# A change to a kernel

A Trainium2 kernel in raw Bass. Each change is traced through the code before it is run; then its result is given, and at the end why.

## The inputs

From the reference program:

~~~python
D_MODEL = 1024
BATCH = 1
SEQ = 2048
DEPTH = 1
DEC_BATCH = 1
DEC_SEQ = 32
PAST_LEN = 4096
CHUNK = 64
HEAD_DIM = 64
N_HEADS = 8
N_KV_HEADS = 2
GROUP = N_HEADS // N_KV_HEADS
ATTN_WIDTH = N_HEADS * HEAD_DIM
KV_WIDTH = N_KV_HEADS * HEAD_DIM
CONV_WIDTH = D_MODEL // 2
MIX_WIDTH = ATTN_WIDTH + CONV_WIDTH
IN_COLS = ATTN_WIDTH + 2 * KV_WIDTH + 2 * CONV_WIDTH
WINDOW = 128
WINDOW_CHUNKS = WINDOW // CHUNK
ROT_DIM = HEAD_DIM // 4
ROPE_THETA = 500000.0
ATTN_SCALE = HEAD_DIM ** -0.5
CONV_K = 31
FFN_CONV_K = 3
D_FF = 2816
PLE_DIM = 256
LN_EPS = 1e-5
DEEPNORM_ALPHA = (2.0 * DEPTH) ** 0.25
DEEPNORM_BETA = (8.0 * DEPTH) ** -0.25
kernel_name = 'hybrid_streaming_conformer_swa_step'
_drawn_inputs = setup_inputs
def setup_inputs(seed: int = 0) -> dict:
    key = jax.random.key(seed)
    ks = jax.random.split(key, 26)
    def nrm(k, shape, scale):
        return jax.random.normal(k, shape, jnp.float32) * scale
    return {
        'x_prompt': nrm(ks[0], (BATCH, SEQ, D_MODEL), 1.0),
        'x_sample': nrm(ks[1], (DEC_BATCH, DEC_SEQ, D_MODEL), 1.0),
        'p_prompt': nrm(ks[2], (DEPTH, BATCH, SEQ, PLE_DIM), 1.0),
        'p_sample': nrm(ks[3], (DEPTH, DEC_BATCH, DEC_SEQ, PLE_DIM), 1.0),
        'cache_attn_k': nrm(ks[4], (DEPTH, DEC_BATCH, WINDOW, N_KV_HEADS, HEAD_DIM), 1.0),
        'cache_attn_v': nrm(ks[5], (DEPTH, DEC_BATCH, WINDOW, N_KV_HEADS, HEAD_DIM), 1.0),
        'state_conv': nrm(ks[6], (DEPTH, DEC_BATCH, CONV_K - 1, CONV_WIDTH), 0.5),
        'state_ffn_conv': nrm(ks[7], (DEPTH, DEC_BATCH, FFN_CONV_K - 1, 2 * D_FF), 1.0),
        'w_in': nrm(ks[8], (DEPTH, D_MODEL, IN_COLS), D_MODEL ** -0.5),
        'attn_sinks': nrm(ks[9], (DEPTH, N_HEADS), 0.5),
        'conv_dw_w': nrm(ks[10], (DEPTH, CONV_K, CONV_WIDTH), CONV_K ** -0.5),
        'conv_dw_b': nrm(ks[11], (DEPTH, CONV_WIDTH), 0.02),
        'conv_ln_g': 1.0 + nrm(ks[12], (DEPTH, CONV_WIDTH), 0.02),
        'conv_ln_b': nrm(ks[13], (DEPTH, CONV_WIDTH), 0.02),
        'w_out': nrm(ks[14], (DEPTH, MIX_WIDTH, D_MODEL), MIX_WIDTH ** -0.5 * DEEPNORM_BETA),
        'ln1_g': 1.0 + nrm(ks[15], (DEPTH, D_MODEL), 0.02),
        'ln1_b': nrm(ks[16], (DEPTH, D_MODEL), 0.02),
        'w_up': nrm(ks[17], (DEPTH, D_MODEL, 2 * D_FF), D_MODEL ** -0.5),
        'ffn_dw_w': nrm(ks[18], (DEPTH, FFN_CONV_K, 2 * D_FF), FFN_CONV_K ** -0.5),
        'ffn_dw_b': nrm(ks[19], (DEPTH, 2 * D_FF), 0.02),
        'w_down': nrm(ks[20], (DEPTH, D_FF, D_MODEL), D_FF ** -0.5 * DEEPNORM_BETA),
        'ln2_g': 1.0 + nrm(ks[21], (DEPTH, D_MODEL), 0.02),
        'ln2_b': nrm(ks[22], (DEPTH, D_MODEL), 0.02),
        'w_pe': nrm(ks[23], (DEPTH, PLE_DIM, D_MODEL), PLE_DIM ** -0.5 * DEEPNORM_BETA),
        'w_pg': nrm(ks[24], (DEPTH, D_MODEL, D_MODEL), D_MODEL ** -0.5),
        'b_pg': nrm(ks[25], (DEPTH, D_MODEL), 0.02),
    }
def setup_inputs(seed=0):
    import zlib
    import numpy as np
    out = dict(_drawn_inputs(seed))
    spreads = {}
    factors = {'attn_sinks': 32.859,
     'conv_dw_b': 6.604,
     'conv_ln_g': 21.598,
     'conv_ln_b': 21.584,
     'ln1_g': 2.805,
     'ln1_b': 2.827,
     'ffn_dw_b': 7.32,
     'ln2_g': 7.561,
     'ln2_b': 7.76,
     'b_pg': 64.0}
    for name, (base, spread) in spreads.items():
        noise = np.random.default_rng([zlib.crc32(name.encode()), seed]).standard_normal(out[name].shape)
        drawn = base * np.exp(spread * noise) if base else spread * noise
        out[name] = jnp.asarray(drawn.astype(out[name].dtype))
    for name, factor in factors.items():
        out[name] = (out[name] * factor).astype(out[name].dtype)
    return out
~~~

## The kernel

This version passes the check below. Parts that the changes do not touch are left out, as marked.

~~~python
import numpy as np
import concourse.bass as bass
from concourse import mybir
F32 = mybir.dt.float32
F32R = mybir.dt.float32r
ALU = mybir.AluOpType
ACT = mybir.ActivationFunctionType
AX = mybir.AxisListType
P = 128
D_MODEL, SEQ, DEC, PAST = 1024, 2048, 32, 4096
CHUNK, HD, N_HEADS, N_KV, WINDOW = 64, 64, 8, 2, 128
ROT, THETA = HD // 4, 500000.0
ATTN_W, KV_W, CONV_W = N_HEADS * HD, N_KV * HD, D_MODEL // 2
CONV_K, FFN_K, D_FF, PLE = 31, 3, 2816, 256
EPS, ALPHA, SCALE = 1e-5, 2.0 ** 0.25, HD ** -0.5
TOKENS = SEQ + DEC
KB = D_MODEL // P
HB = ATTN_W // P
FB = D_FF // P
PB = PLE // P
HALO, FHALO = CONV_K - 1, FFN_K - 1
NEG = -1e30
LENS = [384, 448, 448, 448, 320]
NT = len(LENS)
LAST = NT - 1
STARTS = [sum(LENS[:t]) for t in range(NT)]
GAP = LENS[LAST]
SMP = GAP + FHALO
WIDTH = LENS[:LAST] + [SMP + DEC]
WM = max(WIDTH)
COLS = SEQ + FHALO + DEC
K_CACHE = CHUNK + GAP
K_SMP = K_CACHE + CHUNK
K_COLS = max(CHUNK + WM, K_SMP + DEC)
G_STATE = HALO + GAP
G_SMP = G_STATE + HALO
G_END = G_SMP + DEC
G_COLS = HALO + WM
UNITS = [-(-n // P) for n in LENS[:LAST]] + [-(-LENS[LAST] // P) + 1]
# ... lines 40 to 44 left out
PARAM_COLS = _at
GLU = list(range(2 * HB))
KVQ = list(range(2 * HB, 2 * HB + 2 + HB))
IN_K, IN_V, IN_Q = 2 * HB, 2 * HB + 1, 2 * HB + 2
LATE = [IN_K] + list(range(IN_Q, IN_Q + HB))
N_IN = IN_Q + HB
PARTS = [list(range(0, 8)), list(range(8, 16)), list(range(16, FB))]
PANEL = {"in": 0, "out": N_IN, "pg": N_IN + KB, "u": N_IN + 2 * KB, "d": N_IN + 2 * KB + 2 * FB,
         "pe": N_IN + 2 * KB + 2 * FB + 3 * KB}
PANELS = PANEL["pe"] + KB
MAIN = ("in", "out", "u", "d", "pg", "pe")
MB, WS, RS, FS, XS = 5, 4, 3, 9, 2
CONV_BANK, AUX = 5, 6
X1_LOW_BEHIND, ATT_LOW_BEHIND = (6, 10), 2 * N_IN - 1 - len(LATE) + WS - 1
RUNNING = (("ln1", 0), ("ln1", LAST))
SPREAD = (("ln2", LAST - 1),)
def plan():
    out = []
    def stage(*what):
        out.append(what)
# ... lines 65 to 88 left out
    def first_taps(n):
        while n and left:
            c, k = left[0]
            if k == 31:
                stage("conv_in", 0, c)
            m = min(n, k)
            stage("taps", 0, c, m)
            left[0][1] -= m
            n -= m
            if not left[0][1]:
                left.pop(0)
    def beside(steps):
        for what in steps:
            if type(what) is int:
                first_taps(what)
            else:
                stage(*what)
    ahead = {10: [("vt", 0)], 11: [("scores", 0, 0), 1]}
    after = {1: [6], 2: [7], 3: [("x_split", 1, 0), 7], 4: [2], 5: [9], 6: [2], 7: [("x_split", 1, 1), 2], 8: [2],
             10: [3], 11: [4, ("divide", 0, 0)], 12: [7]}
# ... lines 109 to 114 left out
    after = {0: [10, ("conv_add", 0, 0), ("conv_add", 0, 1), 9], 1: [("table", 1), 1], 2: [("divide", 0, 1), 4], 3: [11],
             4: [("conv_add", 0, 2), 6], 5: [1], 6: [("divide", 0, 2), 4], 7: [1000, ("conv_add", 0, 3)]}
# ... lines 117 to 212 left out
PLAN = plan()
ORDER = [e for e in PLAN if e[0] in MAIN]
NUM = {e: n for n, e in enumerate(ORDER)}
PIECED = (("cln", 0), ("ln2", LAST))
HALVES = 4
LN_NO = {e[1:]: n for n, e in enumerate([e for e in PLAN if e[0] == "tree"])}
LAST_NO = LN_NO["ln2", LAST]
LAST_ACT = 5
PIECES = [slice(k, k + 2) for k in range(0, KB, 2)]
GROUPS = len(ORDER)
assert len(NUM) == GROUPS == NT * PANELS
def cast_behind(n):
    return min(n + (WS - 1 if n < 6 else WS if n < 8 else WS + 1), GROUPS)
SUM_NO = {e: n for n, e in enumerate([e for e in LN_NO if e not in PIECED])}
assert LN_NO["cln", 0] == 0
def signals(n):
    return sum(HB if e == ("cln", 0) else len(pieces(*e)) for e in list(LN_NO)[:n])
def ready_before(t):
    return sum(len(pieces("ln1", i)) for i in range(t))
def pieces(name, t):
    return PIECES if (name, t) in RUNNING + SPREAD else [slice(0, HB if name == "cln" else KB)]
END = signals(LAST_NO)
def panel_of(e):
    return PANEL[e[0]] + (e[2] * KB + e[3] if e[0] == "d" else e[2])
def blocks_in(e):
    return len(PARTS[e[2]]) if e[0] == "d" else PB if e[0] == "pe" else KB
def f_slot(t, j):
    return (t * (FB + PB) + j) % FS
def unit_no(t, u):
    return sum(UNITS[:t]) + u
class Chain:
    def __init__(self, eng, sem):
        self.eng, self.sem, self.n = eng, sem, 0
    def step(self, ins):
        ins.then_inc(self.sem, 1)
        self.n += 1
    def wait(self):
        self.eng.wait_ge(self.sem, self.n)
def build(nc, I, O):
    sem = nc.alloc_semaphore
    at = [-(-nc.sbuf_base // 32) * 32]
    def place(name, cols, dt=F32, offset=None):
        size = int(np.prod(cols)) * 4
        if offset is None:
            offset = at[0]
            at[0] += -(-size // 32) * 32
        return nc.alloc_sbuf_tensor_at(name, [P, *cols], dt, offset=offset)
# ... lines 260 to 264 left out
    a_lo, a_raw = [], []
# ... lines 266 to 269 left out
    res = place("res", [KB, WM])
# ... lines 271 to 279 left out
    x1_raw = place("x1_raw", [KB, WM], F32, offset=f_base)
    g_in = place("g_in", [HB, G_COLS])
    gate = place("gate", [2, WM])
    acc = place("acc", [2, WM])
    u_base = at[0]
    u_out = place("u_out", [2, 2, WM])
    turned = place("turned", [2, WM], offset=u_base)
    xres = place("xres", [XS, WM])
    cos = place("cos", [WM])
    sin = place("sin", [WM])
    sq_base = at[0]
    sq = place("sq", [KB, WM])
    prob = place("prob", [N_HEADS, P], offset=sq_base)
    prob_t = place("prob_t", [N_HEADS, P], offset=sq_base + N_HEADS * P * 4)
    v_tok = place("v_tok", [8, P], offset=sq_base + 2 * N_HEADS * P * 4)
    small_base = sq_base + (2 * N_HEADS + 8) * P * 4
    smx, smax, snm, ssk, ssum, sesk, sden, sinv = (
        place(name, [N_HEADS], offset=small_base + 32 * n)
        for n, name in enumerate(("smx", "smax", "snm", "ssk", "ssum", "sesk", "sden", "sinv")))
    assert (2 * N_HEADS + 8) * P + 8 * N_HEADS <= KB * WM
    par = place("par", [PARAM_COLS])
    u_state = place("u_state", [2 * FB, FHALO])
    u_last = place("u_last", [2, 2 * FB, FHALO])
    ident = place("ident", [P])
    mean8 = place("mean8", [P])
    mean4 = place("mean4", [P])
    u_prev = place("u_prev", [2, 2 * FB, FHALO])
    zero = place("zero", [HB, FHALO])
    eps = place("eps", [1])
    spare = place("spare", [1])
    assert at[0] <= nc.sbuf_usable_end, (at[0], nc.sbuf_usable_end)
    ps = nc.alloc_psum_tensor("ps", [P, 8, 512], F32)
    def prm(name, k=0):
        return par[:, PARAMS[name] + k:PARAMS[name] + k + 1]
    pe_main = sem("pe_main")
    raw_in = [sem(f"raw_in{k}") for k in range(RS)]
    w_hi_done, w_lo_done = sem("w_hi_done"), sem("w_lo_done")
    first_hi, first_lo = sem("first_hi"), sem("first_lo")
    const_in, const_set, zero_set, state_in, cache_in = (
        sem(n) for n in ("const_in", "const_set", "zero_set", "state_in", "cache_in"))
# ... lines 320 to 322 left out
    table_in = sem("table_in")
    xres_in = [sem(f"xres_in{k}") for k in range(XS)]
    p_in, p_hi, p_lo = sem("p_in"), sem("p_hi"), sem("p_lo")
    gate_done, glu_done, qk_done, v_done = (sem(n) for n in ("gate_done", "glu_done", "qk_done", "v_done"))
    conv_in, conv_read, conv_done, halo_done = sem("conv_in"), sem("conv_read"), sem("conv_done"), sem("halo_done")
    z_done, down_done, sig_done, ple_done, ple_added = (
        sem(n) for n in ("z_done", "down_done", "sig_done", "ple_done", "ple_added"))
    tap0_done, taps_done, silu_done, prod_done, f_hi_done, f_lo_done, kept_done = (
        sem(n) for n in ("tap0_done", "taps_done", "silu_done", "prod_done", "f_hi_done", "f_lo_done", "kept_done"))
    sum_done, mean_done, centred, sq_done, sqsum_done, var_done, std_done, scaled, affine_done = (
        sem(n) for n in ("sum_done", "mean_done", "centred", "sq_done", "sqsum_done", "var_done", "std_done", "scaled",
                         "affine_done"))
    hi_done, h_ready, mix_lo, att_hi, att_lo = (
        sem(n) for n in ("hi_done", "h_ready", "mix_lo", "att_hi", "att_lo"))
    vt_done, vtok_done, mask_set, s_done, neg_max, exp_done, prob_done, turn_done, probt_done, o_done, att_done = (
        sem(n) for n in ("vt_done", "vtok_done", "mask_set", "s_done", "neg_max", "exp_done", "prob_done", "turn_done",
                         "probt_done", "o_done", "att_done"))
    end_act, end_dve = sem("end_act"), sem("end_dve")
    last_summed, last_paired = sem("last_summed"), sem("last_paired")
    cln_weighted, cln_sigmoid_done = sem("cln_weighted"), sem("cln_sigmoid_done")
    dve_step, act_step = sem("dve_step"), sem("act_step")
    y_out, rows_out, cache_out = sem("y_out"), sem("rows_out"), sem("cache_out")
    CONSTS = 3
    low = [e[1:] for e in PLAN if e[0] == "lo"]
    hi_no = {e: sum(HB if f == ("cln", 0) else len(pieces(*f)) for f in low[:n]) for n, e in enumerate(low)}
    def bank(e):
        return NUM[e] % MB
    def computed(eng, e):
        eng.wait_ge(pe_main, NUM[e] + 1)
    def last_in(t):
        return max((e for e in ORDER if e[0:2] == ("in", t)), key=NUM.get)
    def taken(eng, e):
        kind, t, k = e[0:3]
# ... lines 356 to 374 left out
    def prompt_and_sample(t, prompt_at, sample_at):
        return [(0, prompt_at, LENS[t])] + ([(SMP, sample_at, DEC)] if t == LAST else [])
    def windows(t):
        return [(CHUNK * c, P) for c in range(LENS[t] // CHUNK)] + ([(K_CACHE, CHUNK + DEC)] if t == LAST else [])
    def unit(t, u):
        smp = t == LAST and u == UNITS[t] - 1
        return (DEC, CHUNK + DEC, True) if smp else (min(P, LENS[t] - u * P), P, False)
    def ln_of(name, t):
        w = WIDTH[t]
        if name == "cln":
            return a_raw[1][:, :, 0:w], a_hi[:, HB:KB, 0:w], a_lo[1][:, :, 0:w], HB, w
        if name == "ln1":
            return h_raw[:, :, 0:w], h_hi[:, :, 0:w], h_lo[:, :, 0:w], KB, w
        return res[:, :, 0:w], None, None, KB, w
    with nc.Block() as block:
        @block.sync
        def _(sp):
# ... lines 392 to 432 left out
            for half in range(2):
# ... lines 434 to 437 left out
                for tok, c, cnt in prompt_and_sample(LAST, STARTS[LAST], SEQ)[:1 if half else 2]:
                    sp.dma_start(y[:, b, c:c + cnt], res[:, b, tok:tok + cnt]).then_inc(y_out, 16)
            sp.wait_ge(rows_out, 7 * 16)
            sp.wait_ge(cache_out, 2 * 16)
            sp.wait_ge(y_out, 16 * (NT + 3))
        @block.gpsimd
        def _(pool):
            pool.memset(zero[:], 0.0).then_inc(zero_set, 1)
            pool.memset(k_ext[:, 0, 0:CHUNK], 0.0)
            pool.memset(v_ext[:, 0, 0:CHUNK], 0.0)
            pool.memset(g_in[:, :, 0:HALO], 0.0)
            pool.memset(mean8[:], 1.0 / D_MODEL)
            pool.memset(mean4[:], 1.0 / CONV_W)
            pool.memset(eps[:], EPS).then_inc(const_set, 1)
            for n, e in enumerate(ORDER):
                w = blocks_in(e) * P
                pool.wait_ge(w_hi_done if n else first_hi, n + 1)
                for half, c in enumerate((slice(0, w // 2), slice(w // 2, w))):
                    if n == 0 and half:
                        pool.wait_ge(w_hi_done, 1)
                    ins = pool.tensor_tensor(w_lo[:, n % WS, c], w_raw[:, n % RS, c], w_hi[:, n % WS, c].bitcast(F32),
                                             ALU.subtract)
                    if n == 0 and half == 0:
                        ins.then_inc(first_lo, 1)
                ins.then_inc(w_lo_done, 1)
                for half, panel in enumerate(X1_LOW_BEHIND):
                    if n == panel:
                        pool.wait_ge(x_hi, 3 + half)
                        for b in range(HB * half, HB * half + HB):
                            pool.tensor_tensor(f_lo[:, b, 0:WIDTH[1]], x1_raw[:, b, 0:WIDTH[1]],
                                               f_hi[:, b, 0:WIDTH[1]].bitcast(F32), ALU.subtract).then_inc(x1_lo, 1)
                if n == ATT_LOW_BEHIND:
                    pool.wait_ge(att_hi, 1)
                    for b in range(HB):
                        pool.tensor_tensor(a_lo[0][:, b, 0:WIDTH[0]], a_raw[0][:, b, 0:WIDTH[0]],
                                           a_hi[:, b, 0:WIDTH[0]].bitcast(F32), ALU.subtract).then_inc(att0_lo, 1)
        @block.tensor
        def _(pe):
            def ready(e):
# ... lines 477 to 486 left out
                elif kind == "u" and k == 0:
                    pe.wait_ge(h_ready, ready_before(t) + (1 if ("ln1", t) in RUNNING else len(pieces("ln1", t))))
                elif kind == "d" and e[3] == 0:
                    pe.wait_ge(f_lo_done, t * FB + PARTS[k][-1] + 1)
                elif kind == "pe" and k == 0:
                    pe.wait_ge(p_lo, t + 1)
            def operands(e):
                kind, t, k = e[0:3]
                w = WIDTH[t]
                if kind in ("d", "pe"):
                    js = [f_slot(t, j) for j in (PARTS[k] if kind == "d" else range(FB, FB + PB))]
                    return [(f_hi[:, s, 0:w], f_lo[:, s, 0:w]) for s in js], w
                if kind == "in" and t == 1:
                    return [(f_hi[:, b, 0:w], f_lo[:, b, 0:w]) for b in range(KB)], w
                if kind in ("in", "out"):
                    return [(a_hi[:, b, 0:w], a_lo[b // HB][:, b % HB, 0:w]) for b in range(KB)], w
                return [(h_hi[:, b, 0:w], h_lo[:, b, 0:w]) for b in range(KB)], w
            def out_half(m):
                e = ("out", 0, m)
                n = NUM[e]
                pe.wait_ge(w_lo_done, n + 1)
                taken(pe, ORDER[n - MB])
                xs, w = operands(e)
                for k in range(HB):
                    if m == 0:
                        pe.wait_ge(att0_lo, k + 1)
                    multiply(n, k, xs[k], ps[:, n % MB, 0:w], k == 0, False)
            def multiply(n, k, x, out, first, last):
                sl, c, (hi, lo) = n % WS, slice(k * P, k * P + P), x
                pe.matmul(out, w_hi[:, sl, c], hi, start=first, stop=False)
                pe.matmul(out, w_hi[:, sl, c], lo, start=False, stop=False)
                return pe.matmul(out, w_lo[:, sl, c], hi, start=False, stop=last)
            def group(e):
# ... lines 520 to 528 left out
                for k in range(done, len(xs)):
# ... lines 530 to 532 left out
                    if e == ("out", 0, 0):
                        pe.wait_ge(mix_lo, k - HB + 1)
                    if e[0] == "u" and e[2] == 0 and ("ln1", e[1]) in RUNNING and k % 2 == 0:
                        pe.wait_ge(h_ready, ready_before(e[1]) + k // 2 + 1)
                    mm = multiply(n, k, xs[k], out, k == 0, k == len(xs) - 1)
                mm.then_inc(pe_main, 1)
            def values_by_token(t):
                pe.wait_ge(v_done, t + 1)
                if t == LAST:
                    pe.wait_ge(cache_in, 32)
                if t == 0:
                    pe.wait_ge(const_in, 16 * CONSTS)
                    pe.wait_ge(const_set, 1)
                else:
                    before = LN_NO["ln2", t - 2] if t >= 2 else LN_NO["ln1", 0]
                    pe.wait_ge(scaled, signals(before + 1))
                for n, (c, keys) in enumerate(windows(t)):
                    mm = pe.transpose(ps[0:keys, AUX + n // 4, n % 4 * P:n % 4 * P + P], v_ext[:, t % 2, c:c + keys], ident[:])
                mm.then_inc(vt_done, 1)
            def scores(t, u):
                rows, keys, smp = unit(t, u)
                first = t == 0 and u == 0
                if u == 0:
                    pe.wait_ge(qk_done, (t + 1) * (1 + HB))
                    pe.wait_ge(vtok_done, t + 1)
# ... lines 558 to 561 left out
                for h in range(HB):
                    for kv in range(N_KV):
# ... lines 564 to 568 left out
                        for ab in range(rows // CHUNK):
                            none = CHUNK if first and ab == 0 else 0
                            c = u * P + ab * CHUNK
                            mm = pe.matmul(ps[CHUNK * ab:CHUNK * ab + CHUNK, AUX + kv, h * P + none:(h + 1) * P],
                                           q[r, h, c:c + CHUNK], k_ext[r, t % 2, c + none:c + P],
                                           start=True, stop=True)
                mm.then_inc(s_done, 1)
            def turn(t, u):
                rows, keys, smp = unit(t, u)
                pe.wait_ge(prob_done, unit_no(t, u) + 1)
                for h in range(N_HEADS):
                    mm = pe.transpose(ps[0:keys, AUX + h // HB, h % HB * P:h % HB * P + rows], prob[0:rows, h, 0:keys],
                                      ident[0:rows, 0:rows])
                mm.then_inc(turn_done, 1)
            def mixed(t, u):
                rows, keys, smp = unit(t, u)
                n = min(rows, CHUNK)
                window = LENS[t] // CHUNK if smp else 2 * u
                pe.wait_ge(probt_done, unit_no(t, u) + 1)
                for kv in range(N_KV):
                    for ab in range(rows // n):
                        mm = pe.matmul(ps[HD * kv:HD * kv + HD, AUX, ab * HB * CHUNK:ab * HB * CHUNK + HB * n],
                                       v_tok[0:keys, window + ab, HD * kv:HD * kv + HD],
                                       prob_t[0:keys, HB * kv:HB * kv + HB, CHUNK * ab:CHUNK * ab + n],
                                       start=True, stop=True)
                mm.then_inc(o_done, 1)
            def mean(name, t, done, arrived, b):
                ones = mean4 if name == "cln" else mean8
                pe.wait_ge(arrived, SUM_NO[name, t] + 1)
                pe.matmul(ps[:, b, 0:WIDTH[t]], ones[:], sq[:, 0, 0:WIDTH[t]], start=True, stop=True).then_inc(done, 1)
            def first_mean(lo, hi):
                w = WIDTH[0]
                if lo == 0:
                    pe.wait_ge(att_done, unit_no(0, UNITS[0]))
                pe.wait_ge(conv_done, hi)
                for c in range(lo, hi):
                    mm = pe.matmul(ps[:, AUX, 0:w], mean4[:], a_raw[1][:, c, 0:w], start=c == 0, stop=c == HB - 1)
                if hi == HB:
                    mm.then_inc(mean_done, 1)
            def first_variance():
                w = WIDTH[0]
                for c in range(HB):
                    pe.wait_ge(sq_done, c + 1)
                    mm = pe.matmul(ps[:, AUX + 1, 0:w], mean4[:], sq[:, c, 0:w], start=c == 0, stop=c == HB - 1)
                mm.then_inc(var_done, 1)
            def last_mean():
                w = WIDTH[LAST]
                pe.wait_ge(scaled, END)
                pe.wait_ge(last_summed, 1)
                pe.matmul(ps[:, AUX, 0:w], mean8[:], sq[:, 0, 0:w], start=True, stop=False)
                pe.wait_ge(down_done, (LAST * 3 + 3) * KB)
                pe.matmul(ps[:, AUX, 0:w], mean8[:], res[:, KB - 1, 0:w], start=False, stop=True).then_inc(mean_done, 1)
            def last_variance():
                w = WIDTH[LAST]
                for n in range(len(PIECES)):
                    if n == 0:
                        pe.wait_ge(sq_done, END + 1)
                    else:
                        pe.wait_ge(last_paired, n)
                    for k in ((0, 1) if n == 0 else (2 * n,)):
                        mm = pe.matmul(ps[:, AUX + 1, 0:w], mean8[:], sq[:, k, 0:w], start=k == 0, stop=k == KB - 2)
                mm.then_inc(var_done, 1)
            for e in PLAN:
                if e[0] in MAIN:
                    group(e)
                elif e[0] == "out_half":
                    out_half(e[1])
                elif e[0] == "first_mean":
                    first_mean(*e[1:])
                elif e[0] == "first_norm":
                    first_variance()
                elif e[0] == "last_mean":
                    last_mean()
# ... lines 642 to 656 left out
        def _(act):
            steps = Chain(act, act_step)
            def cast(n):
                w = blocks_in(ORDER[n]) * P
                act.wait_ge(raw_in[n % RS], 16 * (n // RS + 1))
                if n >= WS:
                    act.wait_ge(pe_main, n - WS + 1)
                act.copy(w_hi[:, n % WS, 0:w], w_raw[:, n % RS, 0:w]).then_inc(w_hi_done, 1)
            def load_x(t):
                src = I["xT"].rearrange("(b p) t -> p b t", p=P)[:, :, STARTS[t]:STARTS[t] + WIDTH[t]]
                if t:
                    computed(act, ("out", t - 1, KB - 1))
                for k in range(2):
                    act.dma_start(a_raw[k][:, :, 0:WIDTH[t]], src[:, HB * k:HB * k + HB]).then_inc(x_in[k], 16)
                if t == LAST:
                    act.wait_ge(halo_done, LAST * HB)
                    act.dma_start(g_in[:, :, G_STATE:G_SMP], I["g_state"]).then_inc(state_in, 16)
                    act.wait_ge(att_done, unit_no(LAST - 1, 0))
                    act.dma_start(k_ext[:, t % 2, K_CACHE:K_SMP], I["kc"][:, WINDOW - CHUNK:]).then_inc(cache_in, 16)
                    act.dma_start(v_ext[:, t % 2, K_CACHE:K_SMP], I["vc"][:, WINDOW - CHUNK:]).then_inc(cache_in, 16)
            def split_x(t, *halves):
                w = WIDTH[t]
                if t == 1:
                    for k in halves:
                        act.wait_ge(x1_in[k], 16)
                        b = slice(HB * k, HB * k + HB)
                        act.copy(f_hi[:, b, 0:w], x1_raw[:, b, 0:w]).then_inc(x_hi, 1)
                else:
                    for k in halves or range(2):
                        act.wait_ge(x_in[k], 16 * max(1, t))
                        act.copy(a_hi[:, HB * k:HB * k + HB, 0:w], a_raw[k][:, :, 0:w]).then_inc(x_hi, 1)
            def load_table(t):
                w = WIDTH[t]
                act.wait_ge(qk_done, t * (1 + HB))
                act.dma_start(cos[:, 0:w], I["cos"][:, STARTS[t]:STARTS[t] + w]).then_inc(table_in, 16)
                act.dma_start(sin[:, 0:w], I["sin"][:, STARTS[t]:STARTS[t] + w]).then_inc(table_in, 16)
            def load_xres(t, m):
                n = t * KB + m
                if n >= XS:
                    act.wait_ge(z_done, n - XS + 1)
                if m == 0 and t:
                    act.wait_ge(p_lo, t)
                act.dma_start(xres[:, n % XS, 0:WIDTH[t]], I["xT"][m * P:m * P + P, STARTS[t]:STARTS[t] + WIDTH[t]]
                              ).then_inc(xres_in[n % XS], 16)
# ... lines 701 to 720 left out
            def conv_input(t, c):
# ... lines 722 to 724 left out
                if n == 0:
                    act.wait_ge(const_set, 1)
                else:
                    act.wait_ge(conv_read, n)
# ... lines 729 to 734 left out
            def first_tap(e):
# ... lines 736 to 746 left out
                if t == LAST:
                    act.copy(u_last[:, 0, b, :], src[:, GAP:GAP + FHALO])
                    act.copy(u_last[:, 1, b, :], src[:, w:w + FHALO]).then_inc(kept_done, 1)
                    steps.step(act.copy(src[:, FHALO + GAP:FHALO + SMP], u_state[:, b, :]))
                    steps.wait()
                if n >= 2:
                    act.wait_ge(f_lo_done if half else prod_done, n - 1)
# ... lines 754 to 759 left out
            def silu(t, j):
                n = t * FB + j
                act.wait_ge(taps_done, 2 * n + 2)
                act.activation(ps[:, bank(("u", t, 2 * j + 1)), 0:WIDTH[t]], u_out[:, n % 2, 0, 0:WIDTH[t]], ACT.Silu
                               ).then_inc(silu_done, 1)
            def f_high(t, j):
                n, s = t * FB + j, t * (FB + PB) + j - FS
                act.wait_ge(prod_done, n + 1)
                slot_read(s)
                act.copy(f_hi[:, f_slot(t, j), 0:WIDTH[t]], ps[:, bank(("u", t, 2 * j + 1)), 0:WIDTH[t]]).then_inc(f_hi_done, 1)
            def slot_read(s):
                if s < 0:
                    return
                t, j = divmod(s, FB + PB)
                if j >= FB:
                    computed(act, ("pe", t, KB - 1))
                else:
                    computed(act, ("d", t, [j in p for p in PARTS].index(True), KB - 1))
            def load_p(t):
                for k in range(PB):
                    act.wait_ge(z_done, (t + 1) * KB)
                    act.dma_start(xres[:, k, 0:WIDTH[t]],
                                  I["pT"][k * P:k * P + P, STARTS[t]:STARTS[t] + WIDTH[t]]).then_inc(p_in, 16)
            def split_p(t):
                act.wait_ge(p_in, 16 * PB * (t + 1))
                for k in range(PB):
                    slot_read(t * (FB + PB) + FB + k - FS)
                    ins = act.copy(f_hi[:, f_slot(t, FB + k), 0:WIDTH[t]], xres[:, k, 0:WIDTH[t]])
                ins.then_inc(p_hi, 1)
            def ple_gate(e):
                _, t, m = e
                n = t * KB + m
                computed(act, e)
                if n >= 2:
                    act.wait_ge(ple_done, n - 1)
                act.activation(gate[:, n % 2, 0:WIDTH[t]], ps[:, bank(e), 0:WIDTH[t]], ACT.Sigmoid, bias=prm("b_pg", m)
                               ).then_inc(sig_done, 1)
            def tokens_of_values(t):
                act.wait_ge(vt_done, t + 1)
                n = LENS[t] // CHUNK
                ins = act.copy(v_tok[:, 0:4, :], ps[:, AUX, :].rearrange("p (c d) -> p c d", c=4))
                if n > 4:
                    ins = act.copy(v_tok[:, 4:n, :], ps[:, AUX + 1, 0:(n - 4) * P].rearrange("p (c d) -> p c d", d=P))
                if t == LAST:
                    keys = CHUNK + DEC
                    ins = act.copy(v_tok[0:keys, n, :], ps[0:keys, AUX + n // 4, n % 4 * P:n % 4 * P + P])
                ins.then_inc(vtok_done, 1)
            def exps(t, u):
                rows, keys, smp = unit(t, u)
                act.wait_ge(neg_max, unit_no(t, u) + 1)
                act.activation(sesk[0:rows], ssk[0:rows], ACT.Exp)
                for h in range(N_HEADS):
                    ins = act.activation(prob[0:rows, h, 0:keys], ps[0:rows, AUX + h // HB, h % HB * P:h % HB * P + keys],
                                         ACT.Exp, bias=snm[0:rows, h:h + 1], scale=SCALE, accum_out=ssum[0:rows, h:h + 1])
                ins.then_inc(exp_done, 1)
            def take_turned(t, u):
                rows, keys, smp = unit(t, u)
                act.wait_ge(turn_done, unit_no(t, u) + 1)
                for b in range(2):
                    ins = act.copy(prob_t[0:keys, HB * b:HB * b + HB, 0:rows],
                                   ps[0:keys, AUX + b, :].rearrange("p (h q) -> p h q", h=HB)[:, :, 0:rows])
                ins.then_inc(probt_done, 1)
# ... lines 822 to 835 left out
            def split_attention(t):
                act.wait_ge(att_done, unit_no(t, UNITS[t]))
                act.copy(a_hi[:, 0:HB, 0:WIDTH[t]], a_raw[0][:, :, 0:WIDTH[t]]).then_inc(att_hi, 1)
            def squares(name, t):
                z, hi, lo, nb, w = ln_of(name, t)
                for n, b in enumerate(pieces(name, t)):
                    act.wait_ge(centred, signals(LN_NO[name, t]) + n + 1)
                    act.activation(sq[:, b, 0:w], z[:, b, :], ACT.Square).then_inc(sq_done, 1)
            def load_functions(func):
                steps.wait()
                steps.step(act.activation(spare[:, 0:1], eps[:, 0:1], func))
            def root(name, t):
                n, w = LN_NO[name, t], WIDTH[t]
                if (name, t) in RUNNING:
                    load_functions(ACT.Sqrt)
                act.wait_ge(var_done, n + 1)
                act.activation(ps[:, AUX + 1, 0:w], ps[:, AUX + 1, 0:w], ACT.Sqrt, bias=eps[:, 0:1]).then_inc(std_done, 1)
            def high(name, t):
                z, hi, lo, nb, w = ln_of(name, t)
                act.wait_ge(affine_done, signals(LN_NO[name, t]) + 1)
                act.copy(hi, z).then_inc(hi_done, 1)
            def cln_sigmoid(t):
                z, hi, lo, nb, w = ln_of("cln", t)
                act.wait_ge(cln_weighted, t)
                act.activation(sq[:, 0:HB, 0:w], z, ACT.Sigmoid).then_inc(cln_sigmoid_done, 1)
            def affine(name, t, *some):
                z, hi, lo, nb, w = ln_of(name, t)
# ... lines 863 to 867 left out
                for n in some or range(len(parts)):
# ... lines 869 to 874 left out
                    if (name, t) in RUNNING:
                        act.wait_ge(affine_done, before + n + 1)
                        act.copy(hi[:, b, :], z[:, b, :]).then_inc(hi_done, 1)
                if name != "ln2" or n < len(parts) - 1:
                    return
                act.wait_ge(affine_done, before + len(parts))
                y = O["yT"].rearrange("(b p) t -> p b t", p=P)
                act.dma_start(y[:, :, STARTS[t]:STARTS[t] + LENS[t]], res[:, :, 0:LENS[t]]).then_inc(y_out, 16)
            def first_norm():
                w = WIDTH[0]
                for c in range(HB):
                    act.wait_ge(centred, c + 1)
                    act.activation(sq[:, c, 0:w], a_raw[1][:, c, 0:w], ACT.Square).then_inc(sq_done, 1)
                load_functions(ACT.Sqrt)
                act.wait_ge(var_done, 1)
# ... lines 890 to 897 left out
            def last_norm():
                w = WIDTH[LAST]
                for n, b in enumerate(PIECES):
                    act.wait_ge(centred, END + n + 1)
                    act.activation(sq[:, b, 0:w], res[:, b, 0:w], ACT.Square).then_inc(sq_done, 1)
                load_functions(ACT.Sqrt)
                act.wait_ge(var_done, LAST_NO + 1)
# ... lines 905 to 912 left out
                y = O["yT"].rearrange("(b p) t -> p b t", p=P)
                act.dma_start(y[:, HB:KB, SEQ:SEQ + DEC], res[:, HB:KB, SMP:SMP + DEC]).then_inc(y_out, 16)
            load_x(0)
            act.wait_ge(const_set, 1)
            steps.step(act.activation(spare[:, 0:1], eps[:, 0:1], ACT.Sigmoid))
            w = HB * P
# ... lines 919 to 985 left out
        def _(dve):
            own = Chain(dve, dve_step)
            def split_x(t):
                w = WIDTH[t]
                for k in range(2):
                    dve.wait_ge(x_hi, 2 * t + 1 + k)
                    ins = dve.tensor_tensor(a_lo[k][:, :, 0:w], a_raw[k][:, :, 0:w],
                                            a_hi[:, HB * k:HB * k + HB, 0:w].bitcast(F32), ALU.subtract)
                    if t == 0 and k == 0:
                        ins.then_inc(x_lo, 1)
                ins.then_inc(x_lo, 1)
            def take_in(e, now=False):
                _, t, k = e
                w, src = WIDTH[t], ps[:, bank(e), :]
# ... lines 1000 to 1029 left out
            def take_out(e):
                _, t, m = e
                w, n = WIDTH[t], t * KB + m
                computed(dve, e)
                dve.wait_ge(xres_in[n % XS], 16 * (n // XS + 1))
                dve.scalar_tensor_tensor(h_raw[:, m, 0:w], xres[:, n % XS, 0:w], ALPHA, ps[:, bank(e), 0:w],
                                         ALU.mult, ALU.add).then_inc(z_done, 1)
            def later_taps(e):
                _, t, b = e
                w, half, n = WIDTH[t], b % 2, t * FB + b // 2
                blk, src, dst = PARAMS["ffn_w"] + 4 * b, ps[:, bank(e), :], u_out[:, n % 2, half, 0:w]
                dve.wait_ge(tap0_done, t * 2 * FB + b + 1)
                own.step(dve.scalar_tensor_tensor(dst, src[:, 1:1 + w], par[:, blk + 1:blk + 2], dst, ALU.mult, ALU.add))
                own.wait()
                dve.scalar_tensor_tensor(dst, src[:, 0:w], par[:, blk:blk + 1], dst, ALU.mult, ALU.add
                                         ).then_inc(taps_done, 1)
            def product(t, j):
                n, w = t * FB + j, WIDTH[t]
                dve.wait_ge(silu_done, n + 1)
                dve.wait_ge(taps_done, 2 * n + 2)
                both = ps[:, bank(("u", t, 2 * j + 1)), 0:w]
                dve.tensor_tensor(both, both, u_out[:, n % 2, 1, 0:w], ALU.mult).then_inc(prod_done, 1)
            def f_low(t, j):
                n, w, s = t * FB + j, WIDTH[t], f_slot(t, j)
                dve.wait_ge(f_hi_done, n + 1)
                dve.tensor_tensor(f_lo[:, s, 0:w], ps[:, bank(("u", t, 2 * j + 1)), 0:w], f_hi[:, s, 0:w].bitcast(F32),
                                  ALU.subtract).then_inc(f_lo_done, 1)
            def split_p(t):
                dve.wait_ge(p_hi, t + 1)
                for k in range(PB):
                    s, w = f_slot(t, FB + k), WIDTH[t]
                    ins = dve.tensor_tensor(f_lo[:, s, 0:w], xres[:, k, 0:w], f_hi[:, s, 0:w].bitcast(F32), ALU.subtract)
                ins.then_inc(p_lo, 1)
# ... lines 1063 to 1076 left out
            def add_low(t):
                w = WIDTH[t]
                dve.wait_ge(down_done, (t * 3 + 1) * KB)
                own.step(dve.scalar_tensor_tensor(res[:, :, 0:w], h_lo[:, :, 0:w].bitcast(F32), ALPHA,
                                                  res[:, :, 0:w], ALU.mult, ALU.add))
            def take_ple(e):
                _, t, m = e
                w, n = WIDTH[t], t * KB + m
                g, r, both = gate[:, n % 2, 0:w], res[:, m, 0:w], ps[:, bank(e), 0:w]
                computed(dve, e)
                dve.wait_ge(sig_done, n + 1)
                dve.wait_ge(down_done, (t * 3 + 1) * KB + KB)
                dve.tensor_tensor(both, both, g, ALU.mult).then_inc(ple_done, 1)
                dve.wait_ge(ple_done, n + 1)
                dve.tensor_tensor(r, r, both, ALU.add).then_inc(ple_added, 1)
            marks = []
            def taps(t, c, count):
# ... lines 1094 to 1098 left out
                for k in range(first, first + count):
# ... lines 1100 to 1105 left out
                    if k >= 2:
                        dve.wait_ge(dve_step, marks[k - 2])
                        ins = dve.scalar_tensor_tensor(dst, src, cw, dst, ALU.mult, ALU.add)
                    elif k:
# ... lines 1110 to 1133 left out
            def maxima(t, u):
# ... lines 1135 to 1145 left out
                dve.tensor_scalar(snm[0:rows], smax[0:rows, :], -1.0, None, ALU.mult)
                dve.tensor_tensor(ssk[0:rows], sk, smax[0:rows, :], ALU.subtract).then_inc(neg_max, 1)
            def divide(t, u):
                rows, keys, smp = unit(t, u)
                dve.wait_ge(exp_done, unit_no(t, u) + 1)
                own.step(dve.tensor_tensor(sden[0:rows, :], ssum[0:rows], sesk[0:rows], ALU.add))
                own.wait()
                own.step(dve.reciprocal(sinv[0:rows, :], sden[0:rows, :]))
                own.wait()
                pr = prob[0:rows, :, 0:keys]
                dve.tensor_tensor(pr, pr, sinv[0:rows, :].unsqueeze(2).broadcast_to([rows, N_HEADS, keys]), ALU.mult
                                  ).then_inc(prob_done, 1)
            def split_attention(t):
                dve.wait_ge(att_hi, t + 1)
                w = WIDTH[t]
                dve.tensor_tensor(a_lo[0][:, :, 0:w], a_raw[0][:, :, 0:w], a_hi[:, 0:HB, 0:w].bitcast(F32), ALU.subtract
                                  ).then_inc(att_lo, 1)
            def tree(src, nb, w, done):
                while nb > 1:
                    nb //= 2
                    ins = dve.tensor_tensor(sq[:, 0:nb, 0:w], src[:, 0:nb, :], src[:, nb:2 * nb, :], ALU.add)
                    src = sq[:, :, 0:w]
                    if nb > 1:
                        own.step(ins)
                        own.wait()
                ins.then_inc(done, 1)
            def sums(name, t):
                if (name, t) in PIECED + RUNNING:
# ... lines 1174 to 1186 left out
            def centre(name, t):
                z, hi, lo, nb, w = ln_of(name, t)
                dve.wait_ge(mean_done, LN_NO[name, t] + 1)
                for b in pieces(name, t):
                    mean = ps[:, AUX, 0:w].unsqueeze(1).broadcast_to([P, b.stop - b.start, w])
                    dve.tensor_tensor(z[:, b, :], z[:, b, :], mean, ALU.subtract).then_inc(centred, 1)
            def running_sum(t, m):
                w = WIDTH[t]
# ... lines 1195 to 1201 left out
                if m == KB - 1:
                    ins.then_inc(sum_done, 1)
                else:
                    own.step(ins)
            def last_run(m):
                total = sq[:, 0, 0:WIDTH[LAST]]
                dve.wait_ge(down_done, (LAST * 3 + 2) * KB + m + 1)
                if m == 1:
                    dve.wait_ge(scaled, END)
                else:
                    own.wait()
                ins = dve.tensor_tensor(total, res[:, 0, 0:WIDTH[LAST]] if m == 1 else total, res[:, m, 0:WIDTH[LAST]], ALU.add)
                if m == KB - 2:
                    ins.then_inc(last_summed, 1)
                else:
                    own.step(ins)
            def square_sums(name, t):
# ... lines 1219 to 1225 left out
                for n in range(1, len(parts)):
                    dve.wait_ge(sq_done, signals(LN_NO[name, t]) + n + 1)
                    own.step(dve.tensor_tensor(both, both, sq[:, parts[n], 0:w], ALU.add))
                    own.wait()
                dve.tensor_tensor(sq[:, 0, 0:w], sq[:, 0, 0:w], sq[:, 1, 0:w], ALU.add).then_inc(sqsum_done, 1)
            def scale(name, t, *some):
                z, hi, lo, nb, w = ln_of(name, t)
# ... lines 1233 to 1244 left out
            def cln_inverse(t):
                std = ps[:, AUX + 1, 0:WIDTH[t]]
                dve.wait_ge(std_done, LN_NO["cln", t] + 1)
                own.step(dve.reciprocal(std, std))
            def cln_affine(t):
                z, hi, lo, nb, w = ln_of("cln", t)
                dve.wait_ge(scaled, signals(LN_NO["cln", t]) + 1)
                for c in range(HB):
                    ins = dve.tensor_scalar(z[:, c, :], z[:, c, :], prm("cln_g", c), prm("cln_b", c), ALU.mult, ALU.add)
                ins.then_inc(cln_weighted, 1)
            def cln_product(t):
                z, hi, lo, nb, w = ln_of("cln", t)
                dve.wait_ge(cln_sigmoid_done, t)
                dve.wait_ge(cln_weighted, t)
                dve.tensor_tensor(z, z, sq[:, 0:HB, 0:w], ALU.mult).then_inc(affine_done, 1)
            def rest(name, t):
                z, hi, lo, nb, w = ln_of(name, t)
                for n, b in enumerate(pieces(name, t)):
                    dve.wait_ge(hi_done, hi_no[name, t] + n + 1)
                    dve.tensor_tensor(lo[:, b, :], z[:, b, :], hi[:, b, :].bitcast(F32), ALU.subtract
                                      ).then_inc(mix_lo if name == "cln" else h_ready, 1)
# ... lines 1266 to 1371 left out
SHUFFLE = [p + ROT // 2 if p < ROT // 2 else p - ROT // 2 if p < ROT else p for p in range(32)]
UP_ORDER = [b for j in range(FB) for b in (j, FB + j)]
def column_panel(w, cols):
    w = w[:, cols]
    p = w.reshape(-1, P, P).transpose(1, 0, 2).reshape(P, -1)
    return np.pad(p, ((0, 0), (0, D_MODEL - p.shape[1])))
# ... lines 1378 to 1394 left out
def tables():
    half = ROT // 2
    freq = (np.float32(THETA) ** (-np.arange(half, dtype=np.float32) * np.float32(2.0 / ROT))).astype(np.float32)
    pos = np.concatenate([np.arange(SEQ), PAST + np.arange(DEC)]).astype(np.float32)
    ang = (pos[None, :] * freq[:, None]).astype(np.float32).astype(np.float64)
    cos, sin = np.ones((P, TOKENS), np.float32), np.zeros((P, TOKENS), np.float32)
    for h in range(0, P, HD):
        cos[h:h + half] = cos[h + half:h + ROT] = np.cos(ang)
        sin[h:h + half] = -np.sin(ang)
        sin[h + half:h + ROT] = np.sin(ang)
    return cos, sin
def with_gap(v):
    return np.concatenate([v[:, :SEQ], np.zeros((v.shape[0], FHALO), np.float32), v[:, SEQ:]], 1)
def blocks_of(v):
    return v.reshape(-1, P).T
def kernel(**inputs):
# ... lines 1411 to 1434 left out
    ins = {k: nc.dram_tensor(f"in_{k}", v.shape, mybir.dt.from_np(v.dtype), kind="ExternalInput").ap() for k, v in arrays.items()}
    outs = {k: nc.dram_tensor(f"out_{k}", v, F32, kind="ExternalOutput").ap() for k, v in shapes.items()}
# ... lines 1437 to 1447 left out
~~~

## The check

Each version is built for the chip and then run in the instruction-level simulator with its race detector on. The run must end, and the outputs must be finite and agree with the reference within bounds. A version can fail by a data race, a semaphore race, a deadlock, NaN or inf, wrong values, a read of memory that it has not written, or a refusal by the build. The simulator fills memory that was never written with NaN and refuses most reads of bytes that still belong to an earlier tile. The race detector takes semaphore waits and drains, with what follows from them, as order. Queue order serves between TensorE's matmuls and transposes, except in the row-tile case below; on another engine it does not order a compute instruction's write after an earlier compute instruction's read, whatever the distance. It also counts as data races, when nothing orders them, two engines on one PSUM bank and 32-partition quadrant, reads included; two matmuls from different row tiles of one tiling mode into one bank and quadrant; and two Pool instructions in which different Q7 cores both read or both write the same 16 partitions, the cores being counted from each operand's start partition. A wait on an engine's compute instruction covers its earlier compute instructions. Most reads of SBUF or PSUM bytes last written under another tensor's name are refused, padding included.

## Change 1, to the kernel above

~~~diff
--- before.py
+++ after.py
@@ -224,6 +224,17 @@
 def cast_behind(n):
     return min(n + (WS - 1 if n < 6 else WS if n < 8 else WS + 1), GROUPS)
 SUM_NO = {e: n for n, e in enumerate([e for e in LN_NO if e not in PIECED])}
+HALVED = [e for e in SUM_NO if e not in RUNNING + SPREAD]
+HALVED_NO = {e: n for n, e in enumerate(HALVED)}
+def halve_at():
+    at, groups = {}, []
+    for e in PLAN:
+        if e[0] in MAIN:
+            groups.append(e)
+        elif e[0] in ("mean", "var") and e[1:] in HALVED:
+            at.setdefault(groups[-2], []).append(e)
+    return at
+HALVE_AT = halve_at()
 assert LN_NO["cln", 0] == 0
 def signals(n):
     return sum(HB if e == ("cln", 0) else len(pieces(*e)) for e in list(LN_NO)[:n])
@@ -289,6 +300,8 @@
     sin = place("sin", [WM])
     sq_base = at[0]
     sq = place("sq", [KB, WM])
+    sum_hi = place("sum_hi", [WM], F32R, offset=sq_base + WM * 4)
+    sum_lo = place("sum_lo", [WM], F32R, offset=sq_base + 2 * WM * 4)
     prob = place("prob", [N_HEADS, P], offset=sq_base)
     prob_t = place("prob_t", [N_HEADS, P], offset=sq_base + N_HEADS * P * 4)
     v_tok = place("v_tok", [8, P], offset=sq_base + 2 * N_HEADS * P * 4)
@@ -301,8 +314,12 @@
     u_state = place("u_state", [2 * FB, FHALO])
     u_last = place("u_last", [2, 2 * FB, FHALO])
     ident = place("ident", [P])
+    mean8_base = at[0]
     mean8 = place("mean8", [P])
+    mean8_r = place("mean8_r", [P], F32R, offset=mean8_base)
+    mean4_base = at[0]
     mean4 = place("mean4", [P])
+    mean4_r = place("mean4_r", [P], F32R, offset=mean4_base)
     u_prev = place("u_prev", [2, 2 * FB, FHALO])
     zero = place("zero", [HB, FHALO])
     eps = place("eps", [1])
@@ -332,6 +349,7 @@
     sum_done, mean_done, centred, sq_done, sqsum_done, var_done, std_done, scaled, affine_done = (
         sem(n) for n in ("sum_done", "mean_done", "centred", "sq_done", "sqsum_done", "var_done", "std_done", "scaled",
                          "affine_done"))
+    sum_halved, sqsum_halved = sem("sum_halved"), sem("sqsum_halved")
     hi_done, h_ready, mix_lo, att_hi, att_lo = (
         sem(n) for n in ("hi_done", "h_ready", "mix_lo", "att_hi", "att_lo"))
     vt_done, vtok_done, mask_set, s_done, neg_max, exp_done, prob_done, turn_done, probt_done, o_done, att_done = (
@@ -340,7 +358,7 @@
     end_act, end_dve = sem("end_act"), sem("end_dve")
     last_summed, last_paired = sem("last_summed"), sem("last_paired")
     cln_weighted, cln_sigmoid_done = sem("cln_weighted"), sem("cln_sigmoid_done")
-    dve_step, act_step = sem("dve_step"), sem("act_step")
+    dve_step, act_step, pool_step = sem("dve_step"), sem("act_step"), sem("pool_step")
     y_out, rows_out, cache_out = sem("y_out"), sem("rows_out"), sem("cache_out")
     CONSTS = 3
     low = [e[1:] for e in PLAN if e[0] == "lo"]
@@ -449,7 +467,23 @@
             pool.memset(mean8[:], 1.0 / D_MODEL)
             pool.memset(mean4[:], 1.0 / CONV_W)
             pool.memset(eps[:], EPS).then_inc(const_set, 1)
+            pool.wait_ge(const_set, 1)
+            pool.tensor_copy(mean8_r[:], mean8[:])
+            pool.tensor_copy(mean4_r[:], mean4[:]).then_inc(const_set, 1)
+            def halve(name, t, arrived, done):
+                w = WIDTH[t]
+                total, hi, lo = sq[:, 0, 0:w], sum_hi[:, 0:w], sum_lo[:, 0:w]
+                pool.wait_ge(arrived, SUM_NO[name, t] + 1)
+                step(pool.tensor_copy(hi, total))
+                pool.wait_ge(pool_step, steps[0])
+                pool.tensor_tensor(lo, total, hi.bitcast(F32), ALU.subtract).then_inc(done, 1)
+            steps = [0]
+            def step(ins):
+                ins.then_inc(pool_step, 1)
+                steps[0] += 1
             for n, e in enumerate(ORDER):
+                for what, *ln in HALVE_AT.get(ORDER[n - WS], ()) if n >= WS else ():
+                    halve(*ln, *((sum_done, sum_halved) if what == "mean" else (sqsum_done, sqsum_halved)))
                 w = blocks_in(e) * P
                 pool.wait_ge(w_hi_done if n else first_hi, n + 1)
                 for half, c in enumerate((slice(0, w // 2), slice(w // 2, w))):
@@ -542,7 +576,7 @@
                     pe.wait_ge(cache_in, 32)
                 if t == 0:
                     pe.wait_ge(const_in, 16 * CONSTS)
-                    pe.wait_ge(const_set, 1)
+                    pe.wait_ge(const_set, 2)
                 else:
                     before = LN_NO["ln2", t - 2] if t >= 2 else LN_NO["ln1", 0]
                     pe.wait_ge(scaled, signals(before + 1))
@@ -593,9 +627,16 @@
                                        start=True, stop=True)
                 mm.then_inc(o_done, 1)
             def mean(name, t, done, arrived, b):
-                ones = mean4 if name == "cln" else mean8
+                ones = mean4[:] if name == "cln" else mean8[:]
+                if (name, t) in HALVED:
+                    ones = mean4_r[:] if name == "cln" else mean8_r[:]
+                    pe.wait_ge(sum_halved if done is mean_done else sqsum_halved, HALVED_NO[name, t] + 1)
+                    pe.matmul(ps[:, b, 0:WIDTH[t]], ones, sum_hi[:, 0:WIDTH[t]], start=True, stop=False)
+                    pe.matmul(ps[:, b, 0:WIDTH[t]], ones, sum_lo[:, 0:WIDTH[t]], start=False, stop=True
+                              ).then_inc(done, 1)
+                    return
                 pe.wait_ge(arrived, SUM_NO[name, t] + 1)
-                pe.matmul(ps[:, b, 0:WIDTH[t]], ones[:], sq[:, 0, 0:WIDTH[t]], start=True, stop=True).then_inc(done, 1)
+                pe.matmul(ps[:, b, 0:WIDTH[t]], ones, sq[:, 0, 0:WIDTH[t]], start=True, stop=True).then_inc(done, 1)
             def first_mean(lo, hi):
                 w = WIDTH[0]
                 if lo == 0:
~~~

### Trace

1. The diff, hunk by hunk.
- Module level adds `HALVED` (the `SUM_NO` entries not in `RUNNING + SPREAD`), `HALVED_NO`, and `HALVE_AT`, which keys each such "mean" or "var" stage by the main group before the last one issued.
- `sum_hi` and `sum_lo`, F32R, [WM] each, are laid over `sq` blocks 1 and 2.
- `mean8_r` and `mean4_r`, F32R, are laid exactly over `mean8` and `mean4`.
- New semaphores are `sum_halved`, `sqsum_halved` and `pool_step`.
- Pool waits on `const_set`, copies `mean8` to `mean8_r` and `mean4` to `mean4_r`, and raises `const_set` to 2. It also gains `halve`, run ahead of certain panels.
- `values_by_token(0)` now waits for `const_set` 2.
- `mean` uses two F32R matmuls for a halved norm and keeps one F32 matmul otherwise.

2. `HALVED` by hand. `SUM_NO` drops `("cln", 0)` and `("ln2", 4)`. `RUNNING` drops `("ln1", 0)` and `("ln1", 4)`, and `SPREAD` drops `("ln2", 3)`. What remains is cln 1..4, ln1 1..3 and ln2 0..2. So `("ln1", 0)`, `("ln1", 4)` and `("ln2", 3)` still go through `ones = ... mean8[:]`, `last_mean` and `last_variance` still use `mean8[:]`, and `first_mean` and `first_variance` still use `mean4[:]`. Both names of each constant therefore stay in use.

3. Can Pool's new waits deadlock? If a mean stage comes after group m+1, its key is group m, and Pool runs `halve` before panel n = m + WS = m + 4. By then Pool has split panels up to m + 3, so PE can run groups up to m + 3 as far as `w_lo` goes. The sum waited for comes before the mean in the plan, so it needs groups no later than m + 1. The mean then waits for `sum_halved`, whose Pool instructions need only that sum. For example m = 100: Pool stops before panel 104, and PE needs only 101 before the mean. The last halved norm in the list is cln 4, with many `u` and `d` groups of the last tile after it, so n stays below `GROUPS`. No cycle shows. The plan lines that place the stages are partly left out.

4. Do the counts agree? `mean` waits for `HALVED_NO + 1`, and Pool increments `done` once per call. If halvings run in the order of the norms, cln 1 gives 1 and the last gives 10. `arrived` is still waited for with `SUM_NO + 1` inside `halve`, which matches one increment of `sum_done` or `sqsum_done` per norm. `pool_step` is incremented by one copy and waited for at `steps[0]`: 1, 2, up to 20 over both kinds. `step` and `steps` are defined before the first call. These counts close.

5. Does overlaying `sum_hi` and `sum_lo` on `sq` race or mix names? Bytes 1792..3583 of `sq` (WM = 448) are block 1, and the next 1792 are block 2. In `tree`, the last add writes `sq[:, 0:1]` and reads block 1; Pool starts only after its `sum_done`. For cln the tree does not write block 2, where `prob` and `prob_t` lie. DVE's earlier attention work precedes its sum, though `sums` and `take_mixed` are partly left out. After PE's matmul, `mean_done` leads to `centred`, then to ACT's squares, which rewrite `sq` before DVE reads it. In the variance half, `var_done`, `std_done` and `scaled` separate PE's reads from later writers. Each `sum_hi` read follows a Pool write under that name. This place closes on the printed lines.

6. Are the operands legal? `pool.tensor_tensor(lo, total, hi.bitcast(F32), ...)` has the form of the weight split, all in SBUF. The Trainium skill's PSUM page says GpSimd cannot touch PSUM; none of the new Pool operands lies there. Both new matmul operands are F32R, and the output is one bank of at most 448 columns. 1/1024 and 1/512 are powers of two, so rounding the constants loses nothing. `halve`'s dependent pair has the wait the GPSIMD page asks for.

7. Does `const_set` still work with two increments? The memset of `eps` takes it to 1 and the copy of `mean4` to 2. Pool waits for 1 before reading `mean8`, so the memsets have landed. ACT's waits for 1 concern constants written before that increment. PE's first reader of the constants waits for 2 in `values_by_token(0)`. Pool's in-place copies use the same partitions on the same cores. No race is found here.

8. Who last wrote `mean4` and `mean8` when they are read under those names? `mean4_r = place("mean4_r", [P], F32R, offset=mean4_base)`, where `mean4_base = at[0]` was taken just before `mean4` was placed. The offsets so far are 32-byte multiples (`at[0]` starts rounded, every size is rounded), so the two cover the same 512 bytes per partition. `pool.tensor_copy(mean4_r[:], mean4[:])` reads `mean4` legally and then makes all those bytes last written as `mean4_r`. Nothing printed writes `mean4` or `mean8` again after the memsets.

9. Is there a read under the old name after that? `first_mean` issues `pe.matmul(ps[:, AUX, 0:w], mean4[:], a_raw[1][:, c, 0:w], ...)` for tile 0. It begins, for lo = 0, with `pe.wait_ge(att_done, ...)`, which needs tile 0's attention. That needs `values_by_token(0)` to have passed `const_set` 2. So the copy has finished on every schedule, and PE reads as `mean4` bytes that `mean4_r` wrote last. The check refuses such a read. The values are right, and the wait makes the order certain rather than removing the fault.

10. The remaining places: `first_variance` repeats this with `mean4`, and `mean("ln1", 0, ...)`, `mean("ln2", 3, ...)`, `last_mean` and `last_variance` do so with `mean8`. The overlay of `prob` on `sq` differs: each of those is written afresh under its own name before its reads.

11. Weighing: the halving protocol, its counts and its ordering close as far as the printed lines go. The constants do not: their in-place conversion changes the owning name, and unhalved norms keep the old name. The first such read is `first_mean`'s `mean4[:]` in tile 0, met on every schedule before any halved norm's matmul. The forecast is a refusal of a read of bytes that belong to another tensor.

Verdict before the run: it reads memory that it has not written, or goes out of bounds (chance of passing: 6 in 100).

### Result

The version read memory that it had not written, or went out of bounds.

~~~text
RuntimeError: Attempt to read data for sbuf tensor mean4_95 (id: 52) accessed memory that's potentially conflicting with
  - mean4_r_96 (line 270, 
~~~

## Trying a fix

Steps 8 to 10 already found this fault. The message's `mean4_95` (id 52) is the tensor read as `mean4[:]`; `mean4_r_96` is the overlay that last wrote its bytes, and line 270 belongs to that conflicting tensor. The message is cut there. A repair can give every later reader the current name.

~~~diff
--- before.py
+++ after.py
@@ -628,5 +628,5 @@
                 mm.then_inc(o_done, 1)
             def mean(name, t, done, arrived, b):
-                ones = mean4[:] if name == "cln" else mean8[:]
+                ones = (mean4_r if name == "cln" else mean8_r)[:].bitcast(F32)
                 if (name, t) in HALVED:
                     ones = mean4_r[:] if name == "cln" else mean8_r[:]
@@ -644,5 +644,5 @@
                 pe.wait_ge(conv_done, hi)
                 for c in range(lo, hi):
-                    mm = pe.matmul(ps[:, AUX, 0:w], mean4[:], a_raw[1][:, c, 0:w], start=c == 0, stop=c == HB - 1)
+                    mm = pe.matmul(ps[:, AUX, 0:w], mean4_r[:].bitcast(F32), a_raw[1][:, c, 0:w], start=c == 0, stop=c == HB - 1)
                 if hi == HB:
                     mm.then_inc(mean_done, 1)
@@ -651,5 +651,5 @@
                 for c in range(HB):
                     pe.wait_ge(sq_done, c + 1)
-                    mm = pe.matmul(ps[:, AUX + 1, 0:w], mean4[:], sq[:, c, 0:w], start=c == 0, stop=c == HB - 1)
+                    mm = pe.matmul(ps[:, AUX + 1, 0:w], mean4_r[:].bitcast(F32), sq[:, c, 0:w], start=c == 0, stop=c == HB - 1)
                 mm.then_inc(var_done, 1)
             def last_mean():
@@ -657,7 +657,7 @@
                 pe.wait_ge(scaled, END)
                 pe.wait_ge(last_summed, 1)
-                pe.matmul(ps[:, AUX, 0:w], mean8[:], sq[:, 0, 0:w], start=True, stop=False)
+                pe.matmul(ps[:, AUX, 0:w], mean8_r[:].bitcast(F32), sq[:, 0, 0:w], start=True, stop=False)
                 pe.wait_ge(down_done, (LAST * 3 + 3) * KB)
-                pe.matmul(ps[:, AUX, 0:w], mean8[:], res[:, KB - 1, 0:w], start=False, stop=True).then_inc(mean_done, 1)
+                pe.matmul(ps[:, AUX, 0:w], mean8_r[:].bitcast(F32), res[:, KB - 1, 0:w], start=False, stop=True).then_inc(mean_done, 1)
             def last_variance():
                 w = WIDTH[LAST]
@@ -668,5 +668,5 @@
                         pe.wait_ge(last_paired, n)
                     for k in ((0, 1) if n == 0 else (2 * n,)):
-                        mm = pe.matmul(ps[:, AUX + 1, 0:w], mean8[:], sq[:, k, 0:w], start=k == 0, stop=k == KB - 2)
+                        mm = pe.matmul(ps[:, AUX + 1, 0:w], mean8_r[:].bitcast(F32), sq[:, k, 0:w], start=k == 0, stop=k == KB - 2)
                 mm.then_inc(var_done, 1)
             for e in PLAN:
~~~

After Pool's copies, every printed matmul reads the constants under the names that wrote them. The F32 view keeps unhalved products in F32, and both constants are exact powers of two. No space, count or wait changes, so the SBUF total stays put. What remains is a left-out reader of the old names, or a fault in the halving that the refusal hid, such as ownership of `sq` blocks 1 and 2. The printed order there closes, so passing is likely. Chance of passing: 80 in 100.

The patched version passed the check.

The pass confirms that reading the constants through `mean4_r` and `mean8_r` removes the refusal, and that no left-out reader of the old names, and no fault in the halving, trips the check. It was not run on a chip. The patch only quiets the check: each edited matmul reads the same bytes as the same F32 values in the same order, under the other name. It adds no wait, and gives up neither an overlap nor a part of the change. No run tested the `mean4` and `mean8` edits apart. The printed lines show no other place to mend.

## Why change 1 failed

The rule is the check's: most reads of bytes last written under another tensor's name are refused, and a matmul's read of its constants is one of these. Before the change each constant had one name, filled once by Pool's memset, and every printed read used that name.

The waits order the copy before the reads but cannot change which name owns the bytes. Reading through the F32 view of the tensor that wrote them uses the name that owns them.

A chip should not be harmed: the bytes are the same under either name, and 1/512 and 1/1024 are powers of two. Not run there.

On a chip. Only the checker objects to this; by the code and the pages no harm to the result on a chip follows (not run).

The trace in hindsight. The forecast was right. Steps 8 and 9 decided it, and they hold. Step 6 overstates one point: the GPSIMD page asks for a wait where a different core wrote the partitions, and `halve`'s pair stays on the same cores. Step 10's list leaves out `mean("ln1", 4, ...)`, which step 2 names among the unhalved norms; the edit to `ones` in `mean` covers it.

Step 3's placing of the stages, including its claim that cln 4 comes last, rested on left-out plan lines, as did step 4's that cln 1 comes first. Step 5 rested partly on the left-out `sums` and `take_mixed`. The patched version keeps the halving protocol and the overlay on `sq`, so the check accepts both. The `mean8` reads that step 10 adds come under the same rule; the failing run stopped before showing them, and the patched version has none left in its printed matmuls.

To carry over. When a change lays a second-named tensor over bytes in use and writes them under the new name, list every later read under the old name, those in paths the change did not convert included. Each should use the name that last wrote the bytes, or follow a fresh write under its own name: most other reads are refused.
